# A change to a kernel

A Trainium2 kernel in raw Bass. Each change is traced through the code before it is run; then its result is given, and at the end why.

## The inputs

From the reference program:

~~~python
D_MODEL = 1024
BATCH = 1
SEQ = 512
DEPTH = 2
DEC_BATCH = 8
DEC_SEQ = 8
PAST_LEN = 1024
PAGE_SIZE = 128
N_MIXERS = 2
N_ATTN_LAYERS = (DEPTH + 1) // 2
N_RWKV_LAYERS = DEPTH // 2
HEAD_DIM = 64
N_HEADS = D_MODEL // HEAD_DIM
N_KV_HEADS = 4
GROUP = N_HEADS // N_KV_HEADS
WINDOW = 128
BLOCK = WINDOW
N_BUCKETS = 32
MAX_DISTANCE = 128
RWKV_HEAD = 64
RWKV_HEADS = D_MODEL // RWKV_HEAD
LORA_DECAY = 64
LORA_AAA = 64
LORA_MV = 32
LORA_GATE = 160
GN_EPS = 64e-5
D_FF = -(-8 * D_MODEL // (3 * 256)) * 256
ALPHA = (2 * DEPTH) ** 0.25
BETA = (8 * DEPTH) ** -0.25
LN_EPS = 1e-5
kernel_name = 'hybrid_swa_sink_rwkv7_deepnorm_step'
~~~

The reference program's inputs, by name, type and shape:

~~~text
x_prompt: float32 [1, 512, 1024]
x_sample: float32 [8, 8, 1024]
cache_win_k: float32 [1, 8, 128, 4, 64]
cache_win_v: float32 [1, 8, 128, 4, 64]
state_shift: float32 [1, 8, 1024]
state_wkv: float32 [1, 8, 16, 64, 64]
rel_bias: float32 [32, 16]
ln_g: float32 [2, 2, 1024]
ln_b: float32 [2, 2, 1024]
attn_w_qkv: float32 [1, 1024, 1536]
attn_b_qkv: float32 [1, 1536]
attn_w_o: float32 [1, 1024, 1024]
attn_b_o: float32 [1, 1024]
attn_sinks: float32 [1, 16]
rwkv_mix: float32 [1, 6, 1024]
rwkv_w_rkv: float32 [1, 3, 1024, 1024]
rwkv_w0: float32 [1, 1024]
rwkv_w1: float32 [1, 1024, 64]
rwkv_w2: float32 [1, 64, 1024]
rwkv_a0: float32 [1, 1024]
rwkv_a1: float32 [1, 1024, 64]
rwkv_a2: float32 [1, 64, 1024]
rwkv_v0: float32 [0, 1024]
rwkv_v1: float32 [0, 1024, 32]
rwkv_v2: float32 [0, 32, 1024]
rwkv_g1: float32 [1, 1024, 160]
rwkv_g2: float32 [1, 160, 1024]
rwkv_k_k: float32 [1, 1024]
rwkv_k_a: float32 [1, 1024]
rwkv_r_k: float32 [1, 16, 64]
rwkv_ln_w: float32 [1, 1024]
rwkv_ln_b: float32 [1, 1024]
rwkv_w_o: float32 [1, 1024, 1024]
ffn_w_gu: float32 [2, 1024, 5632]
ffn_w_down: float32 [2, 2816, 1024]
~~~

## The kernel

This version passes the check below. Parts that the changes do not touch are left out, as marked.

~~~python
from contextlib import ExitStack
import numpy as np
import concourse.bass as bass
from concourse import mybir
from concourse.alu_op_type import AluOpType as ALU
F32 = mybir.dt.float32
F32R = mybir.dt.float32r
ACT = mybir.ActivationFunctionType
AX_X = mybir.AxisListType.X
P = 128
D = 1024
KB = D // P
SEQ = 512
DB, DT = 8, 8
NS = DB * DT
T = SEQ + NS
TH = T // 2
HEADS = 16
KV = 4
GROUP = HEADS // KV
HD = 64
WIN = 128
# ... lines 23 to 27 left out
KEYS = WIN + DT
# ... lines 29 to 32 left out
NPAIR = HEADS // 2
# ... lines 34 to 37 left out
UNITS = NPAIR + 1
L_DECAY, L_AAA, L_GATE = 64, 64, 160
# ... lines 40 to 45 stand in the diff
NROW = 32
def constant_layout():
    sizes = [("ident", P), ("ident2", HD), ("bdones", P), ("centre", P), ("mean", P), ("strict_p", HD), ("incl_p", HD),
             ("strict_s", HD), ("incl_s", HD), ("eye32", HB), ("diag_p", HB), ("diag_s", HB), ("levels", LEVELS * HB),
             ("seqmask", DB), ("eps", 2)]
# ... lines 51 to 104 left out
def build_program(nc, ins, outs, scratch):
    cols, width = constant_layout()
    ctx = ExitStack()
    with ctx:
        def sb(name, shape, dt=F32):
            return ctx.enter_context(nc.sbuf_tensor(name, shape, dt))
        def sem(name):
            return ctx.enter_context(nc.semaphore(name))
        def region(*tensors):
            with ExitStack() as scope:
                return [scope.enter_context(nc.sbuf_tensor(n, s, d)) for n, s, d in tensors]
        cst = sb("cst", [P, width])
        def const(name):
            lo, hi = cols[name]
            return cst[:, lo:hi]
        prm = sb("prm", [P, KB, NROW])
        bqkv = sb("bqkv", [P, QB])
        sink = sb("sink", [P, HEADS])
        sink_s = sb("sink_s", [P, 1])
# ... lines 124 to 129 left out
        (nat, s0t, pci, bm, km, sout, outs_s, bt, tok, ld, l0, lm, xs, xt, yb, a21, yb2, hats, tt_s, gr, tt, zr, oS, g2a, g2b,
         tok_s) = region(
            ("nat", [P, 2, DB, HD], F32), ("s0t", [P, DB, HD], F32), ("pci", [P, DB, HD], F32),
            ("bm", [P, DB, HD], F32), ("km", [P, DB, HD], F32), ("sout", [P, 2, DB, HD], F32), ("outs_s", [P, SEQ], F32),
            ("bt", [P, 2, SEQ], F32), ("tok", [P, 2, 3, SEQ], F32), ("ld", [P, DG], F32), ("l0", [P, DG], F32),
# ... lines 135 to 137 left out
            ("g2a", [P, D], F32), ("g2b", [L_GATE - P, D], F32), ("tok_s", [P, 3, SEQ], F32))
        x, raw, wh, wl, xh, xl, lnw = [ctx.enter_context(nc.sbuf_tensor(n, s, d)) for n, s, d in dense]
# ... lines 140 to 153 stand in the diff
        zh, zl = region(("zh", [P, KB, T], F32R), ("zl", [P, KB, T], F32R))
        rr, kx, vv = [ctx.enter_context(nc.sbuf_tensor(n, s, F32)) for n, s in (
            ("rr", [P, KB, T]), ("kx", [P, KB, T]), ("vv", [P, KB, T]))]
        twa, wa2, sg, reset = [ctx.enter_context(nc.sbuf_tensor(n, s, F32)) for n, s in (
            ("twa", [P, T]), ("wa2", [P, D]), ("sg", [P, 2, T]), ("reset", [P, PADP + PADS]))]
# ... lines 159 to 201 left out
        ps = ctx.enter_context(nc.psum_tensor("ps", [P, 8, 512], F32))
        G0, G1, G2, G3, IV, CU, CS, OB = range(8)
        def psb(b):
            return ps[:, b, :]
        def tk(c):
            return slice(c * CH, (c + 1) * CH)
        def hb(c):
# ... lines 209 to 214 stand in the diff
        def two(ap):
            return ap.rearrange("p a (h n) -> p (a h) n", h=2)
# ... lines 217 to 230 left out
        for ph in order:
# ... lines 232 to 254 left out
        def ev(name):
            if name not in sems:
                sems[name] = sem(name)
            return sems[name]
# ... lines 259 to 266 left out
        def _(sp):
# ... lines 268 to 271 left out
            rows = [(R_LNG, 4, ins["ln_g"].rearrange("a b d -> (a b) d")), (R_LNB, 4, ins["ln_b"].rearrange("a b d -> (a b) d")),
# ... lines 273 to 283 left out
            sp.dma_start(prow[R_BKV:R_BKV + 1, 0:512], ins["attn_b_qkv"][:, D:QKV]).then_inc(ev("p_in"), 16)
            sp.dma_start(relb[0:NBUCKET, :], ins["rel_bias"]).then_inc(ev("b_in"), 16)
            sp.dma_start(onehot[:], ins["onehot"]).then_inc(ev("b_in"), 16)
            sp.dma_start(sink[:], bass.AP(tensor=ins["attn_sinks"].tensor, offset=0, ap=[[0, P], [1, HEADS]])).then_inc(ev("s_in"), 16)
            sp.dma_start(sink_s[:], bass.AP(tensor=ins["attn_sinks"].tensor, offset=0, ap=[[1, HEADS], [0, DT], [1, 1]])
# ... lines 289 to 294 stand in the diff
                        sp.wait_ge(raw_free, 2 * i + (4 * G + s + 1))
# ... lines 296 to 298 left out
            with nc.sync.Fori(0, 2) as i:
                for s in range(2):
                    sp.wait_ge(raw_free, 2 * i + (KB + s + 1))
# ... lines 302 to 309 stand in the diff
                    sp.wait_ge(raw_free, 2 * i + (PH["wo"].n0 + s + 1))
                    for h in range(2):
                        for G in range(2):
                            sp.dma_start(raw[h * HD:(h + 1) * HD, s, G * GROUP:(G + 1) * GROUP, :],
                                         wo[h, :, G, :, bass.ds((2 * i + s) * P, P)]).then_inc(raw_in[s], 16)
            wo_slabs(0)
            sp.wait_ge(ev("tok_taken"), 1)
# ... lines 317 to 323 stand in the diff
            with nc.sync.Fori(1, KB // 2) as i:
                wo_slabs(i)
            def ffn(up, down, layer):
                wgu = ins["ffn_w_gu"][layer].rearrange("(k p) (u n) -> u p k n", p=P, u=2)
                with nc.sync.Fori(0, FB) as i:
# ... lines 329 to 337 left out
            def square(ph, w, x_back=False):
                v = w.rearrange("(k p) n -> p k n", p=P)
                def two_slabs(i):
                    for s in range(2):
                        sp.wait_ge(raw_free, 2 * i + (ph.n0 + s + 1))
                        sp.dma_start(raw[:, s, 0:KB, :], v[:, :, bass.ds((2 * i + s) * P, P)]).then_inc(raw_in[s], 16)
# ... lines 344 to 382 left out
        def _(pool):
# ... lines 384 to 387 left out
            ident = const("ident")
            def split_low(ph):
                with nc.gpsimd.Fori(0, ph.slabs // 2) as i:
                    for s in range(2):
                        pool.wait_ge(hi_done, 2 * i + (ph.n0 + s + 1))
# ... lines 393 to 403 stand in the diff
                for j in range(KB // 2, KB):
                    nc.gpsimd.tensor_tensor(x[:, j, :], x[:, j, :], lnw[:, 0, :], ALU.subtract).then_inc(ev("ln_sub"), 1)
# ... lines 406 to 453 left out
            def operand_low(g):
                pool.wait_ge(op_hi, KB * OP["z"] + g + 1)
                nc.gpsimd.tensor_tensor(zl[:, g, 0:SEQ], oS[:, g % 2, :], zh[:, g, 0:SEQ].bitcast(F32), ALU.subtract).then_inc(op_ready, 1)
            def scaled_keys(i):
# ... lines 458 to 465 left out
                own = spread(pc_s[:], 3, [P, NPAIR, DB, DT])
# ... lines 467 to 492 left out
        def _(pe):
            mm = nc.tensor.matmul
            ident = const("ident")
            def slab(a, s, kb, high, low_, k0, first, last, op=None):
                for k in range(kb):
                    if op is not None:
                        pe.wait_ge(op_ready, KB * OP[op] + k + 1)
                    for w, o in ((wh, high), (wh, low_), (wl, high)):
                        for b, t0 in halves:
                            out = mm(ps[:, 2 * a + b, 0:TH], w[:, s, k, :], o[:, k0 + k, t0:t0 + TH],
# ... lines 503 to 509 stand in the diff
                        pe.wait_ge(raw_free, 2 * i + (ph.n0 + s + 3))
# ... lines 511 to 518 stand in the diff
                    for q in range(2):
                        for s, free in ((0, gate_free), (1, up_free)):
                            pe.wait_ge(raw_free, 4 * i + (up.n0 + 2 * q + s + 3))
                            pe.wait_ge(free, 2 * i + (up.g0 + q + 1))
                            slab(2 * q + s, s, KB, xh, xl, 0, True, True, op)
# ... lines 524 to 551 left out
            for j in range(KB):
                out = nc.tensor.transpose(ps[:, 5, j * NROW:(j + 1) * NROW], prow[0:NROW, j * P:(j + 1) * P], ident[0:NROW, 0:NROW])
            out.then_inc(ev("pT"), 1)
            pe.wait_ge(ev("b_in"), 32)
# ... lines 556 to 646 stand in the diff
            norm(1, PH["dn0"])
            def lora_in(step, products):
                for k in range(KB):
                    pe.wait_ge(ev("mf"), KB * step + k + 1)
                    for w, part, bank in products:
# ... lines 652 to 930 left out
            def slot(s):
# ... lines 932 to 1027 left out
            for t in range(5):
                n_ = P if t < 4 else NS
# ... lines 1030 to 1038 left out
        def _(act):
            A = nc.scalar.activation
            def split_high(ph, t, s):
# ... lines 1042 to 1044 left out
                nc.scalar.copy(wh[:, s, 0:ph.kb, :], raw[:, s, 0:ph.kb, :]).then_inc(hi_done, 1)
            def high_ahead(ph, t, s, last):
                if last:
                    if ph.name in ("v", "dn1"):
                        return
# ... lines 1050 to 1056 stand in the diff
                    for s in range(2):
                        high_ahead(ph, 2 * i + s, s, last)
                        if take:
                            act.wait_ge(wslot_free, 2 * i + (ph.n0 + s + 3))
                            take(2 * i + s, s)
                        if i_ln is not None and (s == 1 or not ph.ffn_down):
                            blk = i if ph.ffn_down else 2 * i + s
                            act.wait_ge(acc_free, blk + (ph.m0 + 3))
                            act.wait_ge(ev("ln_acc"), 2 * blk + (LN_ACC * i_ln + 2))
# ... lines 1066 to 1072 stand in the diff
                    for q in range(2):
                        for s in range(2):
# ... lines 1075 to 1080 left out
                        A(hh[:, bass.ds(2 * i + q, 1), :], hbuf[:, q:q + 1, :], ACT.Copy).then_inc(hid_hi, 1)
# ... lines 1082 to 1109 left out
            for j in range(KB):
                A(xh[:, j, :], x[:, j, :], ACT.Copy).then_inc(op_hi, 1)
# ... lines 1112 to 1119 left out
            act.dma_start(biasT[:], bass.AP(tensor=skew, offset=WIN - 1, ap=[[TOEP - 1, P], [P * TOEP, HEADS], [1, 2 * WIN]])
                          ).then_inc(ev("bias_in"), 16)
            act.dma_start(bias_s[:], bass.AP(tensor=skew, offset=WIN - 1, ap=[[P * TOEP, HEADS], [TOEP - 1, DT], [1, KEYS]])
# ... lines 1123 to 1166 stand in the diff
                outs_stored[0] += 1
# ... lines 1168 to 1175 left out
            act.dma_start(reset[:], ins["reset"]).then_inc(ev("lora_w_in"), 16)
            act.dma_start(w1s, ins["rwkv_w1"].rearrange("a (k p) n -> p (a k) n", p=P)).then_inc(ev("lora_w_in"), 16)
            act.dma_start(a1s, ins["rwkv_a1"].rearrange("a (k p) n -> p (a k) n", p=P)).then_inc(ev("lora_w_in"), 16)
            act.dma_start(g1s, ins["rwkv_g1"].rearrange("a (k p) n -> p (a k) n", p=P)).then_inc(ev("lora_w_in"), 16)
            act.dma_start(wa2[top, :], ins["rwkv_w2"][0]).then_inc(ev("lora_w_in"), 16)
# ... lines 1181 to 1185 left out
            def take_into(dst):
                def take(blk, s):
# ... lines 1188 to 1331 left out
            def operand_high(g):
                act.wait_ge(ev("z"), g + 1)
                A(zh[:, g, 0:SEQ], oS[:, g % 2, :], ACT.Copy).then_inc(op_hi, 1)
# ... lines 1335 to 1426 left out
            for t in range(5):
                n_ = P if t < 4 else NS
# ... lines 1429 to 1436 left out
        def _(dve):
# ... lines 1438 to 1440 left out
            def link(ins_):
                steps[0] += 1
                ins_.then_inc(dv, 1)
                dve.wait_ge(dv, steps[0])
            def split_low(j):
                V.tensor_tensor(xl[:, j, :], x[:, j, :], xh[:, j, :].bitcast(F32), ALU.subtract).then_inc(op_ready, 1)
            def add_blocks(ph, i_x):
                per = 2 if ph.ffn_down else 1
                i_ln = i_x - 1
# ... lines 1450 to 1453 left out
                with V.Fori(0, KB // 2) as i:
                    for a in range(2):
                        dve.wait_ge(wslot_free, i * (2 * per) + (ph.n0 + per * (a + 1) + 2))
                        blk = two(x[:, bass.ds(2 * i + a, 1), :])
# ... lines 1458 to 1523 left out
            V.tensor_scalar(sink_s[:], sink_s[:], -1.0, None, ALU.mult).then_inc(ev("setup_taken"), 1)
# ... lines 1525 to 1530 left out
            with V.Fori(0, QB // 2) as i:
                for a in range(2):
                    dve.wait_ge(wslot_free, 2 * i + (a + 3))
# ... lines 1534 to 1603 stand in the diff
            ffn(0)
            norm(1)
            def mix(operand=None, plain=None):
                if operand and operand[0]:
                    dve.wait_ge(wslot_free, PH[("", "r", "k")[operand[0]]].n1 + 2)
                for j in range(KB + 1):
                    if j < KB and operand:
                        V.scalar_tensor_tensor(mt[:, j % 2, :], xx[:, j, :], col(R_MIX + operand[1], j), x[:, j, :],
                                               ALU.mult, ALU.add).then_inc(ev("mt"), 1)
# ... lines 1613 to 1670 left out
            def bonus_terms(i):
                dve.wait_ge(ev("rt"), i + 1)
                if i:
                    own = rr[:, i - 1, 0:SEQ]
                    V.scalar_tensor_tensor(own, own, col(R_RK, i - 1), kx[:, i - 1, 0:SEQ], ALU.mult, ALU.mult).then_inc(ev("f"), 1)
                    return
                own = rr[:, :, SEQ:T]
# ... lines 1678 to 1701 left out
            def chain_s(q, c):
                dve.wait_ge(ev("st"), NCH * q + c + 1)
                own = pc[:, q % 3, c:c + 1]
# ... lines 1705 to 1820 left out
def kernel(**inputs):
# ... lines 1822 to 1824 left out
    arrays, ins = {}, {}
    for name in INPUTS:
        arrays["in_" + name] = np.ascontiguousarray(inputs[name])
        ins[name] = nc.dram_tensor("in_" + name, inputs[name].shape, F32, kind="ExternalInput").ap()
    arrays["in_constants"] = constants()
    ins["constants"] = nc.dram_tensor("in_constants", arrays["in_constants"].shape, F32, kind="ExternalInput").ap()
    for name, table in (("onehot", bucket_table()), ("reset", scan_resets())):
        arrays["in_" + name] = table
        ins[name] = nc.dram_tensor("in_" + name, table.shape, F32, kind="ExternalInput").ap()
    outs = {name: nc.dram_tensor("out_" + name, shape, F32, kind="ExternalOutput").ap() for name, shape in OUTPUTS}
    scratch = {"table": nc.dram_tensor("table", (HEADS, TOEP), F32, kind="Internal").ap(),
               "spread": nc.dram_tensor("spread", (HEADS, P, TOEP), F32, kind="Internal").ap(),
               "x": nc.dram_tensor("x_kept", (P, KB, T), F32, kind="Internal").ap()}
# ... lines 1838 to 1840 left out
~~~

## The check

Each version is built for the chip and then run in the instruction-level simulator with its race detector on. The run must end, and the outputs must be finite and agree with the reference within bounds. A version can fail by a data race, a semaphore race, a deadlock, NaN or inf, wrong values, a read of memory that it has not written, or a refusal by the build. The simulator fills memory that was never written with NaN and refuses most reads of bytes that still belong to an earlier tile.

## Change 1, to the kernel above

~~~diff
--- before.py
+++ after.py
@@ -40,6 +40,10 @@
 ALPHA = 4 ** 0.25
 KAPPA = float(np.exp(-0.5))
 NEG = -1e30
+NS_BUF = 4
+def attention_units():
+    prompt = [(qb, G, ip) for qb in range(SEQ // WIN) for G in range(2) for ip in range(2)]
+    return prompt[:8] + [("s", 0, 0), ("s", 0, 1)] + prompt[8:]
 TOEP = 384
 (R_LNG, R_LNB, R_BQ, R_BKV, R_BO, R_MIX, R_W0, R_A0, R_KK, R_KA, R_RK, R_GW, R_GB, R_SHIFT) = (
     0, 4, 8, 9, 10, 11, 17, 18, 19, 20, 21, 22, 23, 24)
@@ -140,14 +144,15 @@
         w1s, a1s, g1s = lnw[:, 0, 0:512].rearrange("p (k n) -> p k n", k=KB), \
             lnw[:, 1, 0:512].rearrange("p (k n) -> p k n", k=KB), \
             lnw[:, 2:5, :].rearrange("p a n -> p (a n)")[:, 0:KB * L_GATE].rearrange("p (k n) -> p k n", k=KB)
-        vnb = lnw.rearrange("p a n -> p (a n)")[0:DT, 0:DB * KV * HD].rearrange("p (b n) -> p b n", b=DB)
         xnat, prow, relb, onehot, toep_sb = region(("xnat", [P, 5, D], F32), ("prow", [P, D], F32),
                                            ("relb", [P, HEADS], F32), ("onehot", [NBUCKET + 1, TOEP], F32), ("toep_sb", [HEADS, TOEP], F32))
-        (qkvT, biasT, bias_s, S, PT, vtok, ktok, kvnew, ck, cv, ckT, qs, stat) = region(
+        (qkvT, biasT, bias_s, S, Sn, PT, PTn, vtok, ktok, kvnew, ck, cv, ckT, qs, stat) = region(
             ("qkvT", [P, QB, T], F32), ("biasT", [P, HEADS, 2 * WIN], F32), ("bias_s", [P, KEYS], F32),
-            ("S", [P, 3, 8 * KEYS], F32), ("PT", [P, 2, 8 * P], F32), ("vtok", [P, 4, KV * HD], F32),
+            ("S", [P, NS_BUF, GROUP * (2 * WIN + 1)], F32), ("Sn", [P, 2, 4 * DT], F32), ("PT", [P, 2, 8 * P], F32), ("PTn", [NS, DB // 2, P], F32),
+            ("vtok", [P, 4, KV * HD], F32),
             ("ktok", [P, KV * HD], F32), ("kvnew", [NS, 2, KV * HD], F32), ("ck", [P, DB, KV * HD], F32),
-            ("cv", [P, DB, KV * HD], F32), ("ckT", [P, 2, DB, KEYS], F32), ("qs", [P, 2, DB, GROUP * DT], F32), ("stat", [P, 2, 5, 8], F32))
+            ("cv", [P, DB, KV * HD], F32), ("ckT", [P, 2, DB, WIN], F32), ("qs", [P, 2, DB, GROUP * DT], F32),
+            ("stat", [P, NS_BUF, 3, GROUP], F32))
         hh, hl = region(("hh", [P, FB, T], F32R), ("hl", [P, FB, T], F32R))
         gbuf, hbuf = lnw[:, 0:2, :], lnw[:, 2:4, :]
         yout, = region(("yout", [P, 5, D], F32))
@@ -209,6 +214,11 @@
             return slice(c * HB, (c + 1) * HB)
         def quad(h, side):
             return slice(h * HD + side * HB, h * HD + (side + 1) * HB)
+        ATT = attention_units()
+        def keys_of(unit):
+            return KEYS if unit[0] == "s" else WIN if unit[0] == 0 else 2 * WIN
+        def scores_of(u):
+            return S[:, u % NS_BUF, 0:GROUP * (keys_of(ATT[u]) + 1)].rearrange("p (i w) -> p i w", w=keys_of(ATT[u]) + 1)
         halves = [(0, 0), (1, TH)]
         top, low = slice(0, HD), slice(HD, P)
         heads2 = (top, low)
@@ -289,6 +299,9 @@
                          ).then_inc(ev("s_in"), 16)
             wq = ins["attn_w_qkv"].rearrange("a (k p) n -> p (a k) n", p=P)
             for G in range(2):
+                if G == 1:
+                    sp.dma_start(ck[:], ins["cache_win_k"].rearrange("a b w h d -> w (a b) (h d)")).then_inc(ev("cache_in"), 16)
+                    sp.dma_start(cv[:], ins["cache_win_v"].rearrange("a b w h d -> w (a b) (h d)")).then_inc(ev("cache_in"), 16)
                 heads = wq[:, :, G * 512:(G + 1) * 512].rearrange("p k (h i d) -> p k h (i d)", h=2, i=GROUP)
                 with nc.sync.Fori(0, 2) as i:
                     for s in range(2):
@@ -302,8 +315,6 @@
                     for h in range(2):
                         sp.dma_start(raw[:, s, 0:KB, h * HD:(h + 1) * HD],
                                      wq[:, :, bass.ds((2 * i + s) * P + (D + h * HD), HD)]).then_inc(raw_in[s], 16)
-            sp.dma_start(ck[:], ins["cache_win_k"].rearrange("a b w h d -> w (a b) (h d)")).then_inc(ev("cache_in"), 16)
-            sp.dma_start(cv[:], ins["cache_win_v"].rearrange("a b w h d -> w (a b) (h d)")).then_inc(ev("cache_in"), 16)
             wo = ins["attn_w_o"].rearrange("a (G h i d) n -> h d (a G) i n", G=2, h=2, i=GROUP)
             def wo_slabs(i):
                 for s in range(2):
@@ -317,7 +328,6 @@
             sp.dma_start(outs["pk"].rearrange("a b w h d -> w (a b) (h d)"), ktok[:].unsqueeze(1)).then_inc(ev("kv_kept"), 16)
             sp.dma_start(outs["pv"].rearrange("a b w h d -> w (a b) (h d)"), vtok[:, 3:4, :]).then_inc(ev("kv_kept"), 16)
             for b in range(DB):
-                sp.dma_start(vnb[:, b, :], kvnew[b * DT:(b + 1) * DT, 1, :]).then_inc(ev("vnb_in"), 16)
                 for q, name in enumerate(("sk", "sv")):
                     sp.dma_start(outs[name][0, b, WIN - DT:WIN].rearrange("w h d -> w (h d)"), kvnew[b * DT:(b + 1) * DT, q, :]
                                   ).then_inc(ev("kv_kept"), 16)
@@ -393,11 +403,14 @@
                         nc.gpsimd.tensor_tensor(wl[:, s, 0:ph.kb, :], raw[:, s, 0:ph.kb, :],
                                                 wh[:, s, 0:ph.kb, :].bitcast(F32), ALU.subtract).then_inc(raw_free, 1)
             split_low(PH["qkv"])
-            for u in range(4 * KV):
-                W = WIN if u < KV else 2 * WIN
-                sc = S[:, u % 3, 0:GROUP * W].rearrange("p (i w) -> p i w", w=W)
+            for u, unit in enumerate(ATT):
+                W = WIN if unit[0] == "s" else keys_of(unit)
+                probs, scale = scores_of(u), stat[:, u % NS_BUF, 2, :]
                 pool.wait_ge(ev("recip"), u + 1)
-                nc.gpsimd.tensor_tensor(sc, sc, stat[:, u % 2, 4, 0:GROUP].unsqueeze(2).to_broadcast([P, GROUP, W]), ALU.mult
+                if unit[0] == "s":
+                    nc.gpsimd.tensor_tensor(Sn[:, unit[2], :].rearrange("p (b t) -> p b t", t=DT), probs[:, :, WIN:KEYS],
+                                            scale.unsqueeze(2).to_broadcast([P, GROUP, DT]), ALU.mult)
+                nc.gpsimd.tensor_tensor(probs[:, :, 0:W], probs[:, :, 0:W], scale.unsqueeze(2).to_broadcast([P, GROUP, W]), ALU.mult
                                         ).then_inc(ev("probs"), 1)
             def centre(i_ln):
                 pool.wait_ge(ev("ln_mu"), i_ln + 1)
@@ -503,7 +516,7 @@
                                      start=(first and k == 0 and w is wh and o is high),
                                      stop=(last and k == kb - 1 and w is wl))
                 out.then_inc(wslot_free, 1)
-            def product(name, op, high=xh, low_=xl):
+            def product(name, op, high=xh, low_=xl, before_last=None):
                 ph = PH[name]
                 def two_slabs(i, op=None):
                     for s in range(2):
@@ -511,8 +524,17 @@
                         pe.wait_ge(acc_free, 2 * i + (ph.m0 + s + 1))
                         slab(s, s, ph.kb, high, low_, 0, True, True, op)
                 two_slabs(0, op)
-                with nc.tensor.Fori(1, ph.slabs // 2) as i:
+                with nc.tensor.Fori(1, ph.slabs // 2 - int(before_last is not None)) as i:
                     two_slabs(i)
+                if before_last is not None:
+                    before_last()
+                    two_slabs(ph.slabs // 2 - 1)
+            def cache_keys():
+                pe.wait_ge(ev("cache_in"), 32)
+                for G in range(2):
+                    for b in range(DB):
+                        out = nc.tensor.transpose(ps[:, 4 + 2 * G + b // 4, (b % 4) * P:(b % 4 + 1) * P], ck[:, b, G * P:(G + 1) * P], ident)
+                    out.then_inc(ev("ck_mm"), 1)
             def ffn(i_ffn):
                 up, down = PH[f"gu{i_ffn}"], PH[f"dn{i_ffn}"]
                 def four_slabs(i, op=None):
@@ -556,91 +578,106 @@
             mm(ps[0:HEADS, 6, 0:TOEP], relb[0:NBUCKET + 1, :], onehot[:],
                start=True, stop=True).then_inc(ev("pT"), 1)
             pe.wait_ge(ev("setup_taken"), 3)
-            product("qkv", "x0")
+            product("qkv", "x0", before_last=cache_keys)
             pe.wait_ge(acc_free, PH["qkv"].m1 + 2)
-            for G in range(2):
-                for kv in range(2):
-                    nc.tensor.transpose(ps[0:NS, 4, (kv * 2 + G) * P:(kv * 2 + G + 1) * P],
-                                        qkvT[:, KB + 2 * kv + G, SEQ:T], ident)
-            for G in range(2):
-                out = nc.tensor.transpose(ps[:, 5, G * P:(G + 1) * P], qkvT[:, KB + G, SEQ - WIN:SEQ], ident)
-            for t in range(4):
+            def scores(u):
+                qb, G, ip = ATT[u]
+                W = WIN if qb == 0 else 2 * WIN
+                if u >= 2:
+                    pe.wait_ge(ev("s_taken"), u - 1)
+                for i in range(2):
+                    for par, part in enumerate(heads2):
+                        out = mm(ps[:, 2 * (u % 2) + par, i * W:(i + 1) * W],
+                                 qkvT[part, G * GROUP + 2 * ip + i, qb * WIN:(qb + 1) * WIN],
+                                 qkvT[part, KB + G, (qb + 1) * WIN - W:(qb + 1) * WIN], start=True, stop=True)
+                out.then_inc(ev("s_mm"), 1)
+            def scores_sampled(u):
+                ip = ATT[u][2]
+                pe.wait_ge(ev("s_taken"), u - 1)
+                pe.wait_ge(ev("qs"), 1)
+                for b in range(4 * ip, 4 * ip + 4):
+                    for g in range(KV):
+                        part, G = heads2[g % 2], g // 2
+                        mm(ps[32 * g:32 * (g + 1), 2 * (u % 2), (b % 4) * P:(b % 4 + 1) * P], qs[part, G, b, :], ckT[part, G, b, :],
+                           start=True, stop=True)
+                for b in range(4 * ip, 4 * ip + 4):
+                    for g in range(KV):
+                        part, G = heads2[g % 2], g // 2
+                        out = mm(ps[32 * g:32 * (g + 1), 2 * (u % 2) + 1, (b % 4) * DT:(b % 4 + 1) * DT], qs[part, G, b, :],
+                                 qkvT[part, KB + G, SEQ + b * DT:SEQ + (b + 1) * DT], start=True, stop=True)
+                out.then_inc(ev("s_mm"), 1)
+            def turned(u):
+                pe.wait_ge(ev("probs"), u + 1)
+                if u >= 1:
+                    pe.wait_ge(ev("pt_taken"), u)
+                if u >= 1 and ATT[u - 1][0] == "s":
+                    pe.wait_ge(ev("ptn"), ATT[u - 1][2] + 1)
+                if ATT[u][0] == "s":
+                    rows = slice(32 * ATT[u][2], 32 * ATT[u][2] + 32)
+                    for b in range(4):
+                        nc.tensor.transpose(ps[:, 4, b * P:(b + 1) * P], scores_of(u)[:, b, 0:WIN], ident)
+                    out = mm(ps[rows, 5, 0:P], Sn[:, ATT[u][2], :], ident, start=True, stop=True)
+                else:
+                    for kb in range(keys_of(ATT[u]) // WIN):
+                        for i in range(GROUP):
+                            out = nc.tensor.transpose(ps[:, 4 + kb, i * P:(i + 1) * P], scores_of(u)[:, i, kb * P:(kb + 1) * P], ident)
+                out.then_inc(ev("pt_mm"), 1)
+            def values(u):
+                qb, G, ip = ATT[u]
+                nkb = keys_of(ATT[u]) // WIN
+                pe.wait_ge(ev("pt_taken"), u + 1)
+                if ip == 0 and u >= 4:
+                    pe.wait_ge(ev("o_taken"), u // 2 - 1)
+                for kb in range(nkb):
+                    for par, part in enumerate(heads2):
+                        g = 2 * G + par
+                        out = mm(ps[part, 6 + u // 2 % 2, ip * 256:(ip + 1) * 256], vtok[:, qb - nkb + 1 + kb, g * HD:(g + 1) * HD],
+                                 PT[:, u % 2, kb * 512 + par * 256:kb * 512 + (par + 1) * 256], start=(kb == 0), stop=(kb == nkb - 1))
+                out.then_inc(ev("o_mm"), 1)
+            def values_sampled(u):
+                ip = ATT[u][2]
+                o_s = ps[:, 6 + u // 2 % 2, :].rearrange("p (G b i t) -> p G b i t", G=2, b=DB, i=GROUP)
+                rows = slice(32 * ip, 32 * ip + 32)
+                pe.wait_ge(ev("pt_taken"), u + 1)
+                pe.wait_ge(ev("ptn"), ip + 1)
+                if ip == 0:
+                    pe.wait_ge(ev("o_taken"), u // 2 - 1)
+                else:
+                    pe.wait_ge(ev("o_mm"), u)
                 for G in range(2):
-                    out = nc.tensor.transpose(ps[:, 6 + t // 2, (t % 2) * 256 + G * P:(t % 2) * 256 + (G + 1) * P],
-                                              qkvT[:, KB + 2 + G, t * P:(t + 1) * P], ident)
-            out.then_inc(ev("kv_tok"), 1)
-            units = [(qb, g) for qb in range(SEQ // WIN) for g in range(KV)]
-            U = len(units)
-            pe.wait_ge(ev("tok_taken"), 1)
-            for t in range(U + 3):
+                    for par, part in enumerate(heads2):
+                        g = 2 * G + par
+                        mm(o_s[part, G, 4 * ip:4 * ip + 4].rearrange("p b i t -> p b (i t)"), kvnew[rows, 1, g * HD:(g + 1) * HD],
+                           PTn[rows, :, 32 * g:32 * (g + 1)], start=True, stop=False)
+                    for b in range(4):
+                        for par, part in enumerate(heads2):
+                            g = 2 * G + par
+                            out = mm(o_s[part, G, 4 * ip + b].rearrange("p i t -> p (i t)"), cv[:, 4 * ip + b, g * HD:(g + 1) * HD],
+                                     PT[:, u % 2, b * P + 32 * g:b * P + 32 * (g + 1)], start=False, stop=(b == 3))
+                out.then_inc(ev("o_mm"), 1)
+            U = len(ATT)
+            for t in range(U + 4):
                 if t < U:
-                    qb, g = units[t]
-                    W = WIN if qb == 0 else 2 * WIN
-                    part, G = (top, low)[g % 2], g // 2
-                    if t >= 2:
-                        pe.wait_ge(ev("s_taken"), t - 1)
-                    for i in range(GROUP):
-                        out = mm(ps[:, 2 * (t % 2) + i // 2, (i % 2) * W:(i % 2 + 1) * W],
-                                 qkvT[part, G * GROUP + i, qb * WIN:(qb + 1) * WIN],
-                                 qkvT[part, KB + G, (qb + 1) * WIN - W:(qb + 1) * WIN], start=True, stop=True)
-                    out.then_inc(ev("s_mm"), 1)
-                if 2 <= t <= U + 1:
-                    u = t - 2
-                    nkb = 1 if units[u][0] == 0 else 2
-                    pe.wait_ge(ev("probs"), u + 1)
-                    if u >= 1:
-                        pe.wait_ge(ev("pt_taken"), u)
-                    for kb in range(nkb):
-                        for i in range(GROUP):
-                            W = nkb * WIN
-                            out = nc.tensor.transpose(ps[:, 4 + kb, i * P:(i + 1) * P],
-                                                      S[:, u % 3, i * W + kb * P:i * W + (kb + 1) * P], ident)
-                    out.then_inc(ev("pt_mm"), 1)
-                if t >= 3:
-                    u = t - 3
-                    qb, g = units[u]
-                    nkb = 1 if qb == 0 else 2
-                    part, pair = (top, low)[g % 2], u // 2
-                    pe.wait_ge(ev("pt_taken"), u + 1)
-                    if g % 2 == 0 and pair >= 2:
-                        pe.wait_ge(ev("o_taken"), pair - 1)
-                    for kb in range(nkb):
-                        out = mm(ps[part, 6 + pair % 2, :], vtok[:, qb - nkb + 1 + kb, g * HD:(g + 1) * HD],
-                                 PT[:, u % 2, kb * 512:(kb + 1) * 512], start=(kb == 0), stop=(kb == nkb - 1))
-                    out.then_inc(ev("o_mm"), 1)
-            pe.wait_ge(ev("cache_in"), 32)
-            pe.wait_ge(ev("s_taken"), U)
-            for G in range(2):
-                for b in range(DB):
-                    out = nc.tensor.transpose(ps[:, 2 * G + b // 4, (b % 4) * P:(b % 4 + 1) * P], ck[:, b, G * P:(G + 1) * P], ident)
-            out.then_inc(ev("sampled_mm"), 1)
-            pe.wait_ge(ev("ckT"), 2)
+                    (scores_sampled if ATT[t][0] == "s" else scores)(t)
+                if t == 1:
+                    pe.wait_ge(ev("ckT"), 2)
+                    for G in range(2):
+                        for kv in range(2):
+                            nc.tensor.transpose(ps[0:NS, 4, (kv * 2 + G) * P:(kv * 2 + G + 1) * P],
+                                                qkvT[:, KB + 2 * kv + G, SEQ:T], ident)
+                    for G in range(2):
+                        nc.tensor.transpose(ps[:, 5, G * P:(G + 1) * P], qkvT[:, KB + G, SEQ - WIN:SEQ], ident)
+                    for q in range(4):
+                        for G in range(2):
+                            out = nc.tensor.transpose(ps[:, 6 + q // 2, (q % 2) * 256 + G * P:(q % 2) * 256 + (G + 1) * P],
+                                                      qkvT[:, KB + 2 + G, q * P:(q + 1) * P], ident)
+                    out.then_inc(ev("kv_tok"), 1)
+                    pe.wait_ge(ev("tok_taken"), 1)
+                if 3 <= t <= U + 2:
+                    turned(t - 3)
+                if t >= 4:
+                    (values_sampled if ATT[t - 4][0] == "s" else values)(t - 4)
             pe.wait_ge(ev("o_taken"), U // 2)
-            for b in range(DB):
-                for g in range(KV):
-                    part, G = (top, low)[g % 2], g // 2
-                    out = mm(ps[32 * g:32 * (g + 1), 4 + b // 3, (b % 3) * KEYS:(b % 3 + 1) * KEYS],
-                             qs[part, G, b, :],
-                             ckT[part, G, b, :], start=True, stop=True)
-            out.then_inc(ev("sampled_mm"), 1)
-            pe.wait_ge(ev("sampled_scored"), 2)
-            for b in range(DB):
-                nc.tensor.transpose(ps[:, b // 4, (b % 4) * P:(b % 4 + 1) * P], S[:, 0, b * KEYS:b * KEYS + WIN], ident)
-                out = nc.tensor.transpose(ps[0:DT, 2 + b // 4, (b % 4) * P:(b % 4 + 1) * P],
-                                          S[:, 0, b * KEYS + WIN:(b + 1) * KEYS], ident)
-            out.then_inc(ev("sampled_mm"), 1)
-            pe.wait_ge(ev("sampled_exp"), 2)
-            pe.wait_ge(ev("vnb_in"), 16 * DB)
-            o_s = ps[:, 7, :].rearrange("p (G i b t) -> p G i b t", G=2, i=GROUP, b=DB)
-            for b in range(DB):
-                for g in range(KV):
-                    part, G = (top, low)[g % 2], g // 2
-                    mm(o_s[part, G, :, b, :], cv[:, b, g * HD:(g + 1) * HD], PT[:, 0, b * P + 32 * g:b * P + 32 * (g + 1)],
-                       start=True, stop=False)
-                    out = mm(o_s[part, G, :, b, :], vnb[:, b, g * HD:(g + 1) * HD],
-                             PT[0:DT, 1, b * P + 32 * g:b * P + 32 * (g + 1)], start=False, stop=True)
-            out.then_inc(ev("sampled_mm"), 1)
-            pe.wait_ge(ev("sampled_scored"), 3)
             product("wo", None)
             norm(0, PH["wo"])
             ffn(0)
@@ -1050,7 +1087,7 @@
                     split_high(after(ph.name), s, s)
                 else:
                     split_high(ph, t + 2, s)
-            def product(name, take=None, i_ln=None):
+            def product(name, take=None, i_ln=None, before_last=None):
                 ph = PH[name]
                 rounds = ph.slabs // 2
                 def body(i, last):
@@ -1066,7 +1103,14 @@
                             A(lnw[:, 3:4, :], x[:, bass.ds(blk, 1), :], ACT.Square).then_inc(ev("ln_sq"), 1)
                 with nc.scalar.Fori(0, rounds - 1) as i:
                     body(i, False)
+                if before_last is not None:
+                    before_last()
                 body(rounds - 1, True)
+            def cache_keys():
+                for G in range(2):
+                    act.wait_ge(ev("ck_mm"), G + 1)
+                    A(ckT[:, G].rearrange("p (a b) n -> p a b n", a=2), ps[:, 4 + 2 * G:6 + 2 * G, :].rearrange("p a (b n) -> p a b n", b=4),
+                      ACT.Copy).then_inc(ev("ckT"), 1)
             def ffn(i_ffn):
                 up = PH[f"gu{i_ffn}"]
                 def body(i, last):
@@ -1123,44 +1167,46 @@
                           ).then_inc(ev("bias_in"), 16)
             act.wait_ge(op_ready, KB)
             scale_x(0, R_BO)
-            product("qkv")
-            act.wait_ge(ev("kv_tok"), 1)
-            A(kvnew[:], ps[0:NS, 4, :].rearrange("p (a n) -> p a n", a=2), ACT.Copy)
-            A(ktok[:], ps[:, 5, 0:256], ACT.Copy)
-            A(vtok[:, 0:2, :], ps[:, 6, :].rearrange("p (a n) -> p a n", a=2), ACT.Copy)
-            A(vtok[:, 2:4, :], ps[:, 7, :].rearrange("p (a n) -> p a n", a=2), ACT.Copy).then_inc(ev("tok_taken"), 1)
-            U = 4 * KV
-            for t in range(U + 2):
+            product("qkv", before_last=cache_keys)
+            def exps(u):
+                W, slot = keys_of(ATT[u]), u % NS_BUF
+                act.wait_ge(ev("s_max"), u + 1)
+                for i in range(GROUP):
+                    out = A(scores_of(u)[:, i, :], scores_of(u)[:, i, :], ACT.Exp, scale=-1.0,
+                            bias=stat[:, slot, 0, i:i + 1], accum_out=stat[:, slot, 1, i:i + 1])
+                out.then_inc(ev("s_exp"), 1)
+            def token_values():
+                act.wait_ge(ev("kv_tok"), 1)
+                A(vtok[:].rearrange("p (a q) n -> p a (q n)", a=2), ps[:, 6:8, :], ACT.Copy)
+                A(kvnew[:], ps[0:NS, 4, :].rearrange("p (a n) -> p a n", a=2), ACT.Copy)
+                A(ktok[:], ps[:, 5, 0:256], ACT.Copy).then_inc(ev("tok_taken"), 1)
+            def probs_turned(u):
+                act.wait_ge(ev("pt_mm"), u + 1)
+                if u >= 2:
+                    act.wait_ge(ev("o_mm"), u - 1)
+                n_ = 2 if keys_of(ATT[u]) == 2 * WIN else 1
+                A(PT[:, u % 2, 0:n_ * 512].rearrange("p (a n) -> p a n", a=n_), ps[:, 4:4 + n_, :], ACT.Copy).then_inc(ev("pt_taken"), 1)
+            def operand_high(pair):
+                act.wait_ge(ev("o_mm"), 2 * pair + 2)
+                qb, G = ATT[2 * pair][0:2]
+                bank = psb(6 + pair % 2)
+                if qb == "s":
+                    for h in range(2):
+                        out = A(xh[:, h * GROUP:(h + 1) * GROUP, SEQ:T].rearrange("p i (b t) -> p i b t", t=DT),
+                                bank[:, h * 256:(h + 1) * 256].rearrange("p (b i t) -> p i b t", b=DB, i=GROUP), ACT.Copy)
+                else:
+                    out = A(xh[:, G * GROUP:(G + 1) * GROUP, qb * WIN:(qb + 1) * WIN], bank.rearrange("p (i q) -> p i q", i=GROUP), ACT.Copy)
+                out.then_inc(ev("o_high"), 1)
+            U = len(ATT)
+            for t in range(U + 5):
                 if t < U:
-                    slot, W = t % 2, WIN if t < KV else 2 * WIN
-                    act.wait_ge(ev("s_max"), t + 1)
-                    for i in range(GROUP):
-                        A(S[:, t % 3, i * W:(i + 1) * W], S[:, t % 3, i * W:(i + 1) * W], ACT.Exp,
-                          bias=stat[:, slot, 0, i:i + 1], accum_out=stat[:, slot, 1, i:i + 1])
-                    A(stat[:, slot, 3, 0:GROUP], stat[:, slot, 2, 0:GROUP], ACT.Exp).then_inc(ev("s_exp"), 1)
-                if t >= 2:
-                    u = t - 2
-                    n_ = 1 if u < KV else 2
-                    act.wait_ge(ev("pt_mm"), u + 1)
-                    if u >= 2:
-                        act.wait_ge(ev("o_mm"), u - 1)
-                    A(PT[:, u % 2, 0:n_ * 512].rearrange("p (a n) -> p a n", a=n_), ps[:, 4:4 + n_, :], ACT.Copy).then_inc(ev("pt_taken"), 1)
-            act.wait_ge(ev("sampled_mm"), 1)
-            for G in range(2):
-                for q in range(2):
-                    out = A(ckT[:, G, 4 * q:4 * q + 4, 0:WIN], ps[:, 2 * G + q, :].rearrange("p (b n) -> p b n", b=4), ACT.Copy)
-            out.then_inc(ev("ckT"), 1)
-            act.wait_ge(ev("sampled_scored"), 1)
-            for b in range(DB):
-                A(S[:, 0, b * KEYS:(b + 1) * KEYS], S[:, 0, b * KEYS:(b + 1) * KEYS], ACT.Exp,
-                  bias=stat[:, 0, 0, b:b + 1], accum_out=stat[:, 0, 1, b:b + 1])
-            A(stat[:, 0, 3, :], stat[:, 0, 2, :], ACT.Exp).then_inc(ev("sampled_exp"), 1)
-            act.wait_ge(ev("sampled_mm"), 3)
-            act.wait_ge(ev("o_mm"), U)
-            for q in range(2):
-                A(PT[:, 0, q * 512:(q + 1) * 512], ps[:, q, :], ACT.Copy)
-                out = A(PT[0:DT, 1, q * 512:(q + 1) * 512], ps[0:DT, 2 + q, :], ACT.Copy)
-            out.then_inc(ev("sampled_exp"), 1)
+                    exps(t)
+                if t == 1:
+                    token_values()
+                if 3 <= t <= U + 2:
+                    probs_turned(t - 3)
+                if t >= 6 and t % 2 == 0:
+                    operand_high((t - 6) // 2)
             product("wo", i_ln=0)
             for q, (new, old) in enumerate((("sk", "cache_win_k"), ("sv", "cache_win_v"))):
                 act.dma_start(outs[new][0, :, 0:WIN - DT], ins[old][0, :, DT:WIN]).then_inc(stored, 16)
@@ -1534,70 +1580,70 @@
                     V.tensor_scalar(two(qkvT[:, bass.ds(2 * i + a, 1), :]), acc(a), bqkv[:, bass.ds(2 * i + a, 1)], None,
                                     ALU.add).then_inc(acc_free, 1)
             dve.wait_ge(ev("bias_in"), 32)
-            units = [(qb, g) for qb in range(SEQ // WIN) for g in range(KV)]
-            U = len(units)
-            for t in range(U + 4):
+            for G in range(2):
+                out = V.tensor_copy(qs[:, G].rearrange("p b (i t) -> p i b t", i=GROUP),
+                                    qkvT[:, G * GROUP:(G + 1) * GROUP, SEQ:T].rearrange("p i (b t) -> p i b t", b=DB))
+            out.then_inc(ev("qs"), 1)
+            def negated_scores(u):
+                qb, G, ip = ATT[u]
+                W, slot, sc = keys_of(ATT[u]), u % NS_BUF, scores_of(u)
+                dve.wait_ge(ev("s_mm"), u + 1)
+                if u >= NS_BUF:
+                    dve.wait_ge(ev("pt_mm"), u - NS_BUF + 1)
+                if qb == "s":
+                    V.tensor_copy(sc[:, :, W], sink_s[:].to_broadcast([P, GROUP]))
+                    V.scalar_tensor_tensor(sc[:, :, 0:WIN], psb(2 * (u % 2)).rearrange("p (b w) -> p b w", w=WIN), -HD ** -0.5,
+                                           bias_s[:, 0:WIN].unsqueeze(1).to_broadcast([P, GROUP, WIN]), ALU.mult, ALU.subtract)
+                    out = V.scalar_tensor_tensor(sc[:, :, WIN:KEYS],
+                                                 ps[:, 2 * (u % 2) + 1, 0:GROUP * DT].rearrange("p (b w) -> p b w", w=DT), -HD ** -0.5,
+                                                 bias_s[:, WIN:KEYS].unsqueeze(1).to_broadcast([P, GROUP, DT]), ALU.mult, ALU.subtract)
+                else:
+                    V.tensor_copy(sc[:, :, W].rearrange("p (h i) -> p h i", h=2),
+                                  sink[:].rearrange("p (G h i) -> p G h i", G=2, h=2)[:, G, :, 2 * ip:2 * ip + 2])
+                    for par in range(2):
+                        g = 2 * G + par
+                        out = V.scalar_tensor_tensor(sc[:, 2 * par:2 * par + 2, 0:W],
+                                                     ps[:, 2 * (u % 2) + par, 0:2 * W].rearrange("p (i w) -> p i w", w=W), -HD ** -0.5,
+                                                     biasT[:, g * GROUP + 2 * ip:g * GROUP + 2 * ip + 2, 2 * WIN - W:2 * WIN],
+                                                     ALU.mult, ALU.subtract)
+                out.then_inc(ev("s_taken"), 1)
+                dve.wait_ge(ev("s_taken"), u + 1)
+                V.tensor_reduce(stat[:, slot, 0, :], sc, AX_X, ALU.min).then_inc(ev("s_max"), 1)
+            def reciprocals(u):
+                dve.wait_ge(ev("s_exp"), u + 1)
+                V.reciprocal(stat[:, u % NS_BUF, 2, :], stat[:, u % NS_BUF, 1, :]).then_inc(ev("recip"), 1)
+            def new_probs(u):
+                ip = ATT[u][2]
+                rows = slice(32 * ip, 32 * ip + 32)
+                dve.wait_ge(ev("pt_mm"), u + 1)
+                V.tensor_tensor(PTn[rows], ps[rows, 5, 0:P].unsqueeze(1).to_broadcast([32, 4, P]),
+                                const("seqmask")[rows, 4 * ip:4 * ip + 4].unsqueeze(2).to_broadcast([32, 4, P]), ALU.mult
+                                ).then_inc(ev("ptn"), 1)
+            def operand_low(pair):
+                dve.wait_ge(ev("o_high"), pair + 1)
+                qb, G = ATT[2 * pair][0:2]
+                bank = psb(6 + pair % 2)
+                if qb == "s":
+                    for h in range(2):
+                        own = slice(h * GROUP, (h + 1) * GROUP)
+                        out = V.tensor_tensor(xl[:, own, SEQ:T].rearrange("p i (b t) -> p i b t", t=DT),
+                                              bank[:, h * 256:(h + 1) * 256].rearrange("p (b i t) -> p i b t", b=DB, i=GROUP),
+                                              xh[:, own, SEQ:T].bitcast(F32).rearrange("p i (b t) -> p i b t", t=DT), ALU.subtract)
+                else:
+                    own, tok_ = slice(G * GROUP, (G + 1) * GROUP), slice(qb * WIN, (qb + 1) * WIN)
+                    out = V.tensor_tensor(xl[:, own, tok_], bank.rearrange("p (i q) -> p i q", i=GROUP), xh[:, own, tok_].bitcast(F32),
+                                          ALU.subtract)
+                out.then_inc(ev("o_taken"), 1)
+            U = len(ATT)
+            for t in range(U + 5):
                 if t < U:
-                    qb, g = units[t]
-                    slot, W = t % 2, WIN if qb == 0 else 2 * WIN
-                    dve.wait_ge(ev("s_mm"), t + 1)
-                    if t >= 3:
-                        dve.wait_ge(ev("pt_mm"), t - 2)
-                    if t >= 2:
-                        dve.wait_ge(ev("probs"), t - 1)
-                    sc = S[:, t % 3, 0:GROUP * W].rearrange("p (i w) -> p i w", w=W)
-                    banks = ps[:, 2 * slot:2 * slot + 2, 0:2 * W].rearrange("p a (i w) -> p a i w", w=W)
-                    for a in range(2):
-                        out = V.scalar_tensor_tensor(sc[:, 2 * a:2 * a + 2, :], banks[:, a], HD ** -0.5,
-                                                     biasT[:, g * GROUP + 2 * a:g * GROUP + 2 * a + 2, 2 * WIN - W:2 * WIN],
-                                                     ALU.mult, ALU.add)
-                    out.then_inc(ev("s_taken"), 1)
-                    dve.wait_ge(ev("s_taken"), t + 1)
-                    st = stat[:, slot]
-                    link(V.tensor_reduce(st[:, 4, 0:GROUP], sc, AX_X, ALU.max))
-                    link(V.scalar_tensor_tensor(st[:, 0, 0:GROUP], st[:, 4, 0:GROUP], -1.0, sink[:, g * GROUP:(g + 1) * GROUP],
-                                                ALU.mult, ALU.min))
-                    V.tensor_tensor(st[:, 2, 0:GROUP], st[:, 0, 0:GROUP], sink[:, g * GROUP:(g + 1) * GROUP],
-                                    ALU.subtract).then_inc(ev("s_max"), 1)
+                    negated_scores(t)
                 if 1 <= t <= U:
-                    u = t - 1
-                    st = stat[:, u % 2]
-                    dve.wait_ge(ev("s_exp"), u + 1)
-                    link(V.tensor_tensor(st[:, 4, 0:GROUP], st[:, 1, 0:GROUP], st[:, 3, 0:GROUP], ALU.add))
-                    V.reciprocal(st[:, 4, 0:GROUP], st[:, 4, 0:GROUP]).then_inc(ev("recip"), 1)
-                if t >= 5 and t % 2 == 1:
-                    pair = (t - 5) // 2
-                    qb, G = pair // 2, pair % 2
-                    blk, tok = slice(G * GROUP, (G + 1) * GROUP), slice(qb * WIN, (qb + 1) * WIN)
-                    bank = ps[:, 6 + pair % 2, :].rearrange("p (i q) -> p i q", i=GROUP)
-                    dve.wait_ge(ev("o_mm"), 2 * pair + 2)
-                    link(V.tensor_copy(xh[:, blk, tok], bank))
-                    V.tensor_tensor(xl[:, blk, tok], bank, xh[:, blk, tok].bitcast(F32), ALU.subtract).then_inc(ev("o_taken"), 1)
-            for G in range(2):
-                V.tensor_copy(qs[:, G].rearrange("p b (i t) -> p i b t", i=GROUP),
-                              qkvT[:, G * GROUP:(G + 1) * GROUP, SEQ:T].rearrange("p i (b t) -> p i b t", b=DB))
-                out = V.tensor_copy(ckT[:, G, :, WIN:KEYS], qkvT[:, KB + G, SEQ:T].rearrange("p (b t) -> p b t", b=DB))
-            out.then_inc(ev("ckT"), 1)
-            dve.wait_ge(ev("sampled_mm"), 2)
-            st = stat[:, 0]
-            sc = S[:, 0, :].rearrange("p (b w) -> p b w", b=DB)
-            for q in range(3):
-                n_ = 3 if q < 2 else 2
-                out = V.scalar_tensor_tensor(sc[:, 3 * q:3 * q + n_, :],
-                                             ps[:, 4 + q, 0:n_ * KEYS].rearrange("p (b w) -> p b w", w=KEYS), HD ** -0.5,
-                                             bias_s[:].unsqueeze(1).to_broadcast([P, n_, KEYS]), ALU.mult, ALU.add)
-            link(out)
-            link(V.tensor_reduce(st[:, 4, :], sc, AX_X, ALU.max))
-            link(V.tensor_scalar(st[:, 0, :], st[:, 4, :], -1.0, sink_s[:], ALU.mult, ALU.min))
-            V.tensor_scalar(st[:, 2, :], st[:, 0, :], sink_s[:], None, ALU.subtract).then_inc(ev("sampled_scored"), 1)
-            dve.wait_ge(ev("sampled_exp"), 1)
-            link(V.tensor_tensor(st[:, 4, :], st[:, 1, :], st[:, 3, :], ALU.add))
-            link(V.reciprocal(st[:, 4, :], st[:, 4, :]))
-            V.tensor_tensor(sc, sc, st[:, 4, :].unsqueeze(2).to_broadcast([P, DB, KEYS]), ALU.mult).then_inc(ev("sampled_scored"), 1)
-            dve.wait_ge(ev("sampled_mm"), 4)
-            bank = ps[:, 7, :].rearrange("p (k n) -> p k n", k=KB)
-            link(V.tensor_copy(xh[:, :, SEQ:T], bank))
-            V.tensor_tensor(xl[:, :, SEQ:T], bank, xh[:, :, SEQ:T].bitcast(F32), ALU.subtract).then_inc(ev("sampled_scored"), 1)
+                    reciprocals(t - 1)
+                if 3 <= t <= U + 2 and ATT[t - 3][0] == "s":
+                    new_probs(t - 3)
+                if t >= 6 and t % 2 == 0:
+                    operand_low((t - 6) // 2)
             add_blocks(PH["wo"], 1)
             norm(0)
             dve.wait_ge(ev("kv_kept"), KV_STORES)
~~~

### Trace

1. Hunks in order.
 - `NS_BUF = 4` and `attention_units()`: 16 prompt units, with two `"s"` units inserted after the first 8.
 - Region: `vnb` goes; `S`, `stat` and `ckT` change shape; `Sn` and `PTn` are new.
 - Helpers `keys_of` and `scores_of`.
 - SP: `ck`/`cv` loads move between the two `G` rounds; the `vnb` DMA goes.
 - Pool: normalisation per unit, writing `Sn` for sampled units.
 - PE: `before_last=cache_keys` (banks 4-7, `ck_mm`); a new attention pipeline on banks 0-3 (scores), 4-5 (turned), 6-7 (outputs).
 - ACT: `cache_keys`, `exps`, `token_values`, `probs_turned`, `operand_high`.
 - DVE: `qs`, `negated_scores`, `reciprocals`, `new_probs`, `operand_low`.

2. Unit table. u=0..3 is qb 0, 4..7 is qb 1, 8 and 9 are sampled (ip 0, 1), 10..17 are qb 2 and 3. U=18, 9 pairs. The sampled pair is 4, bank `6 + u // 2 % 2` = 6 on PE and `6 + pair % 2` = 6 on ACT and DVE. They agree.

3. Does the larger region fit? In bytes per partition: `qkvT` 27648, `biasT` 16384, `bias_s` 544, `S` 4·1028·4=16448, `Sn` 256, `PT` 8192, `PTn` 2048, `vtok` 4096, `ktok` 1024, `kvnew` 2048, `ck` 8192, `cv` 8192, `ckT` 8192, `qs` 2048, `stat` 192: 105504, against 100448 before. `hh`+`hl` are 2·22·576·4=101376 on the same base, so the phase peak rises by 4128 over that one. If the weight slabs are 11 blocks deep and `lnw` has five rows of T, `x`/`xh`/`xl` are 55296, slabs 33792, `lnw` 11520, constants and parameters about 5532: 106140. The sum is 211644 against about 208 KiB. The `dense` list and lines 124 to 129 are left out, so the total cannot be fixed; a residual risk remains.

4. Moved cache load. SP issues it after slabs 0-3 of qkv. PE runs `two_slabs(0)`, `Fori(1, 5)`, then `cache_keys`, then round 5. ACT runs bodies 0..4, then `cache_keys`. Could ACT starve PE's slabs 10 and 11? Body 4 calls `split_high(ph, t + 2, s)` for 10 and 11 before `cache_keys`, needing only slabs 8 and 9, which PE finishes first. No cycle. `pe.wait_ge(ev("cache_in"), 32)` is both full DMA increments, satisfying the Trainium skill's DMA page that only the full count proves the data landed. `ck` starts about 78688 bytes into the region, past the 27712 bytes of `xnat`..`toep_sb`, so loading it early hits none of those.

5. Banks 4-7. Products use banks 0-3. ACT reads 4-5 after `ck_mm` 1 while PE writes 6-7. PE reuses 4-7 at t=1 behind `pe.wait_ge(ev("ckT"), 2)`, then waits `tok_taken` after the token transposes. ACT runs exps(0), exps(1), then `token_values`; exps(1) needs scores(1), issued before PE blocks. Closed.

6. Score sign. Old code took min of -max and `sink`, then subtracted `sink`, so `sink` holds the negated value; `sink_s` is visibly negated. New entries are -(score·scale)-bias, with the negated sink in column W. Min gives -max; Exp with scale -1 and that bias gives exp(score-max), and `accum_out` over W+1 columns includes the sink. The mask becomes +1e30, whose exp is 0. No inf.

7. Column W is written by an unsignalled `tensor_copy`, then read by `tensor_reduce` after `dve.wait_ge(ev("s_taken"), u + 1)`. Is the copy covered? Two or more later DVE instructions and a completion wait stand between them. The PSUM page gives strict FIFO, and the DVE page says a semaphore or an intervening op removes the stale read. Closed.

8. Slot reuse with four buffers. For u=4, `pt_mm` 1 means PE has read `S` slot 0 of unit 0, and that followed Pool's `probs`. For u=17, `pt_mm` 14 covers unit 13. `stat[...,2,:]` of unit u-4 was read by Pool before that same point. `stat[...,1,:]` is read by `reciprocals(u-4)`, earlier on DVE than `s_max` for u. Closed.

9. Prompt scores: the `top` and `low` contraction halves are different row tiles. The PSUM page raises a collision for different row tiles of one tiling mode in one bank × quadrant. Here `2 * (u % 2) + par` gives each half its own bank. In sampled scores both halves share a bank but quadrant `32 * g` differs, and each quadrant sees one row tile. Closed.

10. Sampled turning. Unit 8: four transposes in bank 4, and `Sn.T` into rows 0-31 of bank 5; unit 9 uses rows 32-63. Pool writes `Sn` before signalling with the second op: each Q7 core finishes its share of the first before the second, so `probs` covers both. ACT copies bank 4 only (`n_`=1), DVE reads bank 5. turned(9) waits `ptn` 1 and turned(10) waits 2, so neither bank is rewritten under a reader. `seqmask` values are not printed; the mask needed is row//8 == sequence, which its name and width DB match.

11. Sampled values. `PTn[rows, :, 32g:32g+32]` is [32,4,32], output 4 sequences × 32 columns. Its start=True clears the bank on quadrants of `part` only, and par 0 and 1 lie in disjoint quadrants. The `cv` products then add onto set bits. G=1 starts only after G=0's sums end, so clearing bits loses nothing. Do unstopped columns b=0..2 matter? The Trainium skill's PSUM page says `last_mm` has no effect on hardware; the simulator's treatment is not shown. Row tiles: ip=0 uses rows 0-31, ip=1 rows 32-63, same bank and quadrants; `pe.wait_ge(ev("o_mm"), u)` with u=9 demands unit 8 complete. Within a unit, the K=128 products cover the narrow tile's rows.

12. Output evacuation. ACT reads the bank, signals `o_high`, and DVE reads only after it, so no two engines meet. PE at u=4 waits `o_taken` 1, at u=8 waits 3, at u=16 waits 7: pair-2 taken. `PT` slot u%2 is rewritten after `o_mm` u-1. Layouts `(i q)` for prompt and `(b i t)` for sampled match the written columns.

13. Deadlock by iteration. PE iteration t needs DVE t-2, ACT t-1 (`pt_taken`) and, for `ptn`, DVE t-1. ACT t-1 needs `s_max` of DVE t-1, which needs PE scores t-1 and `pt_mm` t-4, from PE iteration t-2. Tail: PE ends t=21 with values(17); ACT and DVE end t=22 with pair 8, giving `o_taken` 9 = U//2. Then `wo` starts with `xh`, `xl` complete and banks 0-3 free.

14. Removed `vnb_in` and `sampled_*`: every printed wait goes with its increment; waits in left-out lines cannot be checked.

15. Weighing. No fault was found. The riskiest access is the second sampled unit's K=32 product into bank 6, closed by the `o_mm` self-wait. Remaining doubt: space, then the stop flags. The forecast is a pass.

Verdict before the run: it passes the check (chance of passing: 77 in 100).

### Result

The version passed the check. It also gave the right result on a Trainium2 chip.

## Why change 1 passed

A near version was refused by the build:

~~~text
AssertionError: matmul: the stationary operand (lhsT) lowers to [[4112, 128], [137, 4], [1, 8]], which must be a [K, M] pattern with exactly one free dimension (got 3 dims including the partition dim); slice or rearrange lhsT so its free dims merge (the compiler back end: "RHS AP can only have one free dimension")
  line 1878, in kernel: build_program(nc, ins, outs, scratch)
  line 501, in build_program: @block.tensor
  line 671, in _: turned(t - 3)
  line 615, in turned: out = nc.tensor.transpose(ps[rows, 5, 0:P], scores_of(u)[:, :, WIN:KEYS], ident)
~~~

From that version to this one (the hunks that bear on the fault; 3 others are left out):

~~~diff
--- before.py
+++ after.py
@@ -147,7 +147,7 @@
         xnat, prow, relb, onehot, toep_sb = region(("xnat", [P, 5, D], F32), ("prow", [P, D], F32),
                                            ("relb", [P, HEADS], F32), ("onehot", [NBUCKET + 1, TOEP], F32), ("toep_sb", [HEADS, TOEP], F32))
-        (qkvT, biasT, bias_s, S, PT, PTn, vtok, ktok, kvnew, ck, cv, ckT, qs, stat) = region(
+        (qkvT, biasT, bias_s, S, Sn, PT, PTn, vtok, ktok, kvnew, ck, cv, ckT, qs, stat) = region(
             ("qkvT", [P, QB, T], F32), ("biasT", [P, HEADS, 2 * WIN], F32), ("bias_s", [P, KEYS], F32),
-            ("S", [P, NS_BUF, GROUP * (2 * WIN + 1)], F32), ("PT", [P, 2, 8 * P], F32), ("PTn", [NS, DB // 2, P], F32),
+            ("S", [P, NS_BUF, GROUP * (2 * WIN + 1)], F32), ("Sn", [P, 2, 4 * DT], F32), ("PT", [P, 2, 8 * P], F32), ("PTn", [NS, DB // 2, P], F32),
             ("vtok", [P, 4, KV * HD], F32),
             ("ktok", [P, KV * HD], F32), ("kvnew", [NS, 2, KV * HD], F32), ("ck", [P, DB, KV * HD], F32),
@@ -405,8 +405,12 @@
             split_low(PH["qkv"])
             for u, unit in enumerate(ATT):
-                probs = scores_of(u)[:, :, 0:keys_of(unit)]
+                W = WIN if unit[0] == "s" else keys_of(unit)
+                probs, scale = scores_of(u), stat[:, u % NS_BUF, 2, :]
                 pool.wait_ge(ev("recip"), u + 1)
-                nc.gpsimd.tensor_tensor(probs, probs, stat[:, u % NS_BUF, 2, :].unsqueeze(2).to_broadcast([P, GROUP, keys_of(unit)]),
-                                        ALU.mult).then_inc(ev("probs"), 1)
+                if unit[0] == "s":
+                    nc.gpsimd.tensor_tensor(Sn[:, unit[2], :].rearrange("p (b t) -> p b t", t=DT), probs[:, :, WIN:KEYS],
+                                            scale.unsqueeze(2).to_broadcast([P, GROUP, DT]), ALU.mult)
+                nc.gpsimd.tensor_tensor(probs[:, :, 0:W], probs[:, :, 0:W], scale.unsqueeze(2).to_broadcast([P, GROUP, W]), ALU.mult
+                                        ).then_inc(ev("probs"), 1)
             def centre(i_ln):
                 pool.wait_ge(ev("ln_mu"), i_ln + 1)
@@ -613,5 +617,5 @@
                     for b in range(4):
                         nc.tensor.transpose(ps[:, 4, b * P:(b + 1) * P], scores_of(u)[:, b, 0:WIN], ident)
-                    out = nc.tensor.transpose(ps[rows, 5, 0:P], scores_of(u)[:, :, WIN:KEYS], ident)
+                    out = mm(ps[rows, 5, 0:P], Sn[:, ATT[u][2], :], ident, start=True, stop=True)
                 else:
                     for kb in range(keys_of(ATT[u]) // WIN):
~~~

The easiest place to break was turning the sampled units' new-key probabilities. In `S` they lie as four runs of 8, each 137 elements after the last (`KEYS + 1`). The near version passed `scores_of(u)[:, :, WIN:KEYS]` to a transpose. The message shows that as the stationary operand `[[4112, 128], [137, 4], [1, 8]]`, and refuses it because a stationary operand needs exactly one free dimension. This rule comes from the message.

Here Pool writes the scaled values into `Sn[:, unit[2], :]`, 4·8 = 32 adjacent elements, and PE runs `mm(ps[rows, 5, 0:P], Sn[:, ATT[u][2], :], ident, start=True, stop=True)`. The free dimensions merge into one of 32, and the product with `ident` is the same transpose, on 32 partitions.

The packing is safe. Pool writes `Sn` from columns that the following in-place multiply, limited to `0:W` with W = `WIN`, leaves alone. Both instructions start at partition 0, so each Q7 core keeps its own 16 partitions, and `probs`, attached to the second, follows each core's share of the first. PE waits with `pe.wait_ge(ev("probs"), u + 1)`. Each sampled unit has its own `Sn` half, so nothing is overwritten. The other transposes take one run, such as `scores_of(u)[:, b, 0:WIN]`.

The trace in hindsight. The forecast was right. Steps 8 to 13 decided it by closing slot reuse, bank sharing and the wait cycle. Recounted: 105504 against 100448 bytes, `pt_mm` 14 for u=17, `o_taken` 9 at the end. Step 10 followed who writes `Sn` and when, but never tested the free dimensions of the stationary operand, which is the refusal that the near version met. The pass settles step 3's doubt about space, which rested on left-out declarations, and step 11's doubt about the stop flags, on the simulator; the chip result was right too. Step 10 also took the contents of `seqmask` from its name and width, and step 14 could not see waits in left-out lines; the pass supports both.

To carry over. When a change feeds a strided slice of a wider buffer to a transpose or as `lhsT`, write out its step and count pairs and check that the free dimensions merge into one. If they do not, check that a packed copy exists and is complete before the wait that PE uses.
